# A change to a kernel

A Trainium2 kernel in raw Bass for eight cores. Each change is traced through the code before it is run; then its result is given, and at the end why.

## The inputs

From the reference program:

~~~python
D_MODEL = 1024
BATCH = 1
SEQ = 1024
DEPTH = 1
CHUNK = 64
HEAD_DIM = 64
A_HEADS = 8
A_KV_HEADS = 2
A_GROUP = A_HEADS // A_KV_HEADS
A_WINDOW = 128
A_WINDOW_CHUNKS = A_WINDOW // CHUNK
B_HEADS = 4
Q_BLOCK = 128
C_WIDTH = 512
CONV_WIDTH = 3
D_FF = -(-8 * D_MODEL // (3 * 256)) * 256
A_WIDTH = A_HEADS * HEAD_DIM
B_WIDTH = B_HEADS * 2 * HEAD_DIM
N_BRANCH = 3
SPLIT_SIZES = (A_HEADS * HEAD_DIM, A_KV_HEADS * HEAD_DIM, A_KV_HEADS * HEAD_DIM,
               B_HEADS * 2 * HEAD_DIM, B_HEADS * 2 * HEAD_DIM, B_HEADS * 2 * HEAD_DIM,
               C_WIDTH, C_WIDTH, C_WIDTH)
SPLIT_POINTS = tuple(int(v) for v in np.cumsum(SPLIT_SIZES)[:-1])
IN_WIDTH = sum(SPLIT_SIZES)
ALPHA = (2 * DEPTH) ** 0.25
BETA = (8 * DEPTH) ** -0.25
NEG = -1e30
EPS = 1e-5
kernel_name = 'hybrid_chunk_causal_encoder'
_drawn_inputs = setup_inputs
def setup_inputs(seed: int = 0) -> dict:
    key = jax.random.key(seed)
    ks = jax.random.split(key, 20)
    f32 = jnp.float32
    nrm = lambda k, shape, scale: jax.random.normal(k, shape, f32) * scale
    return {
        'x': nrm(ks[0], (BATCH, SEQ, D_MODEL), 1.0),
        'w_in': nrm(ks[1], (DEPTH, D_MODEL, IN_WIDTH), D_MODEL ** -0.5),
        'sink': nrm(ks[2], (DEPTH, A_HEADS), 0.5),
        'lam_q1': nrm(ks[3], (DEPTH, HEAD_DIM), 0.1),
        'lam_k1': nrm(ks[4], (DEPTH, HEAD_DIM), 0.1),
        'lam_q2': nrm(ks[5], (DEPTH, HEAD_DIM), 0.1),
        'lam_k2': nrm(ks[6], (DEPTH, HEAD_DIM), 0.1),
        'subln_g': 1.0 + nrm(ks[7], (DEPTH, 2 * HEAD_DIM), 0.02),
        'conv_w': nrm(ks[8], (DEPTH, CONV_WIDTH, C_WIDTH), CONV_WIDTH ** -0.5),
        'w_branch': nrm(ks[9], (DEPTH, N_BRANCH, A_WIDTH, D_MODEL), BETA * A_WIDTH ** -0.5),
        'w_gate': nrm(ks[10], (DEPTH, D_MODEL, N_BRANCH * D_MODEL), D_MODEL ** -0.5),
        'b_gate': nrm(ks[11], (DEPTH, N_BRANCH * D_MODEL), 0.01),
        'w_out': nrm(ks[12], (DEPTH, D_MODEL, D_MODEL), BETA * D_MODEL ** -0.5),
        'ln1_g': 1.0 + nrm(ks[13], (DEPTH, D_MODEL), 0.02),
        'ln1_b': nrm(ks[14], (DEPTH, D_MODEL), 0.01),
        'w_ffn_in': nrm(ks[15], (DEPTH, D_MODEL, 2 * D_FF), D_MODEL ** -0.5),
        'w_ffn_down': nrm(ks[16], (DEPTH, D_FF, D_MODEL), BETA * D_FF ** -0.5),
        'ln2_g': 1.0 + nrm(ks[17], (DEPTH, D_MODEL), 0.02),
        'ln2_b': nrm(ks[18], (DEPTH, D_MODEL), 0.01),
    }
def setup_inputs(seed=0):
    import zlib
    import numpy as np
    out = dict(_drawn_inputs(seed))
    spreads = {}
    factors = {'sink': 200.0,
     'lam_q1': 8.0,
     'lam_k1': 8.0,
     'lam_q2': 200.0,
     'lam_k2': 5.06,
     'subln_g': 28.799,
     'b_gate': 8.0,
     'ln1_b': 5.487,
     'ln2_g': 23.878,
     'ln2_b': 48.138}
    for name, (base, spread) in spreads.items():
        noise = np.random.default_rng([zlib.crc32(name.encode()), seed]).standard_normal(out[name].shape)
        drawn = base * np.exp(spread * noise) if base else spread * noise
        out[name] = __import__('jax').numpy.asarray(drawn.astype(out[name].dtype))
    for name, factor in factors.items():
        out[name] = (out[name] * factor).astype(out[name].dtype)
    return out
~~~

## The kernel

This version passes the check below. Parts that the changes do not touch are left out, as marked.

~~~python
import math
import numpy as np
import concourse.bass as bass
from concourse import mybir
from concourse.alu_op_type import AluOpType as ALU
from contextlib import ExitStack
F32 = mybir.dt.float32
F32R = mybir.dt.float32r
BF16 = mybir.dt.bfloat16
ACT = mybir.ActivationFunctionType
CORES = 8
PART = 128
HALF = 512
TOKENS = 1024
OWN = TOKENS // CORES
WIDTH = 1024
KT = WIDTH // PART
CHUNK = 64
CHUNKS = TOKENS // CHUNK
HEAD = 64
A_HEADS = 8
A_GROUP = 4
A_KEYS = 3 * CHUNK
B_HEADS = 4
C_TILES = 4
TAPS = 3
HALO = TAPS - 1
BRANCH_KT = 4
D_FF = 2816
FF_COLS = 256
FF_STEPS = D_FF // FF_COLS
X_PIECES = 4
X_COLS = TOKENS // X_PIECES
FIRST_PIECES = 4
QUARTERS = 4
QUARTER = WIDTH // QUARTERS
PIECES = [range(0, 2), range(2, 3), range(3, 4)]
ALPHA = 2.0 ** 0.25
EPS = 1e-5
LAMBDA_INIT = 0.8 - 0.6 * math.exp(-0.3 * 0)
Q_SCALE = -(HEAD ** -0.5)
RMS_SHIFT = 2.0 ** -20
MASKED = 1e32
COL_QA = 0
COL_KA = A_HEADS * HEAD
COL_QB = COL_KA + 4 * HEAD
COL_KB = COL_QB + HALF
COL_VB = COL_KB + HALF
COL_CB = COL_VB + HALF
COL_CC = COL_CB + HALF
COL_CU = COL_CC + HALF
BLOCK = 2048
RING = 6
SPLIT_BUFFERS = 3
EARLY = 2
MORE = 2
UNITS = [(2, 0), (2, 1), (0, 0), (1, 0), (0, 1), (1, 1)]
class Script:
    def __init__(self):
        self.blocks, self.left, self.split = [], [], []
        self.steps = []
        self.hi_steps, self.lo_steps = 0, 0
        self.hi_buffer, self.hi_before = {}, {}
        self.queue = [(n, None) for n in range(SPLIT_BUFFERS + MORE)]
        self.away = True
        self.write()
        last = len(self.split)
        self.steps = [step for step in self.steps if step[0] not in ("hi", "lo") or step[1] < last]
    def do(self, *steps):
        self.steps += steps
    def his(self, most=RING):
        for _ in range(min(most, len(self.queue))):
            self.hi_buffer[self.hi_steps], self.hi_before[self.hi_steps] = self.queue.pop(0)
            self.steps.append(("hi", self.hi_steps))
            self.hi_steps += 1
    def los(self, most=RING):
        for _ in range(min(most, self.hi_steps - self.lo_steps)):
            self.steps.append(("lo", self.lo_steps))
            self.lo_steps += 1
    def splits(self, most=RING):
        self.his(most)
        self.los()
    def take(self, name, split=True):
        if split:
            self.split.append(len(self.blocks))
        self.blocks.append(name)
    def leave(self, name):
        b = self.blocks.index(name)
        self.left.append(name)
        if b in self.split:
            buffer = self.hi_buffer[self.split.index(b)]
            if buffer < SPLIT_BUFFERS or not self.away:
                self.queue.append((buffer, name))
    def write(self):
        do, take, leave = self.do, self.take, self.leave
        his, los, splits = self.his, self.los, self.splits
        def gate(u, part):
            take(("gate", u, part))
            do(("gate", u, part))
            leave(("gate", u, part))
        def branch(u):
            take(("branch", u))
            do(("branch", u))
            leave(("branch", u))
        def open_gate(u):
            do(("gbias", u), ("sigmoid", u))
        def keys(h, half):
            if h % 2 == half == 0:
                take(("k", h // 2))
            do(("k", h, half))
            if h % 2 == half == 1:
                leave(("k", h // 2))
        def values(part, first, last):
            for j in range(first, last):
                do(("v", part, j))
# ... lines 116 to 135 left out
        for part in range(2):
# ... lines 137 to 146 left out
        for part in range(2):
# ... lines 148 to 255 left out
                    do(("resid", half))
                    if half:
                        do(("resid", 2))
                else:
                    los()
                his(1)
        do(("norm1",), ("x1turn", 0), ("x1turn", 1))
        take(("ffn", 0, 0))
        do(("ffn", 0, 0, 0))
        los(1)
        do(("x1turn", 2), ("x1turn", 3), ("ffn", 0, 0, 1))
        leave(("ffn", 0, 0))
        his(1)
        los(1)
        for i in range(FF_STEPS + 1):
# ... lines 271 to 275 left out
                        leave(("ffn", i, part))
                    if part:
                        do(("act", i))
                    his(1)
                    if i < FF_STEPS - 1 or not part:
                        los(1)
            if i == 0:
                do(("keep",))
            if 1 <= i <= FF_STEPS:
                do(("hturn", i - 1))
            if i == FF_STEPS - 1:
                los(1)
            if 2 <= i < FF_STEPS:
                take(("down", i - 2))
# ... lines 290 to 295 left out
        last = range(FF_STEPS - 2, FF_STEPS)
        for i in last:
            take(("down", i))
        for piece in range(len(PIECES)):
# ... lines 300 to 304 left out
SCRIPT = Script()
BLOCKS = SCRIPT.blocks
AT = {name: n for n, name in enumerate(BLOCKS)}
SPLITS = SCRIPT.split
SPLIT_AT = {n: s for s, n in enumerate(SPLITS)}
RING_GROWS = {AT["branch", 4]: range(RING, RING + EARLY),
# ... lines 311 to 314 left out
    places, before, turns = [], [], []
# ... lines 316 to 320 left out
        n, last = queue.pop(0)
# ... lines 322 to 325 left out
RING_PLACE, RING_BEFORE, RING_TURN = ring_places()
def build_program(nc):
    def given(name, shape):
        return nc.dram_tensor(name, shape, F32, kind="ExternalInput").ap()
# ... lines 330 to 334 left out
    taps = given("taps", [PART, C_TILES, TAPS])
    gate_bias = given("gate_bias", [len(UNITS), HALF])
    lambdas = given("lambdas", [1, 4 * HEAD])
    sink = given("sink", [1, A_HEADS])
    subln_g = given("subln_g", [PART, 1])
    norms = given("norms", [4, WIDTH])
    out = nc.dram_tensor("out", [OWN, WIDTH], F32, kind="ExternalOutput").ap()
    ctx = ExitStack()
    with ctx:
        place = [1152]
        def put(name, shape, dt=F32, at=None):
            size = 2 if dt == BF16 else 4
            for n in shape[1:]:
                size *= n
            at = place if at is None else at
            t = nc.alloc_sbuf_tensor_at(name, shape, dt, offset=at[0])
            at[0] = (at[0] + size + 31) // 32 * 32
            assert at[0] <= 229344, (name, at[0])
            return t
        def over(name, lower, shape, dt=F32):
            return put(name, shape, dt, [lower])
        def sem(name):
            return ctx.enter_context(nc.semaphore(name))
# ... lines 358 to 368 left out
        x_hi = put("x_hi", x_shape, F32R)
# ... lines 370 to 379 left out
        for first, lower, count in ((RING, prob_at, EARLY), (RING + EARLY, values_at, MORE)):
# ... lines 381 to 408 left out
        neg_sink = put("neg_sink", [PART, A_HEADS])
        gain_in = put("gain_in", [PART, 1])
        rms_gain = put("rms_gain", [PART, 1])
        rms_eps = put("rms_eps", [PART, 1])
        ln_eps = put("ln_eps", [PART, 1])
        root_unused = put("root_unused", [PART, 1])
        a_low = put("a_low", [PART, A_HEADS])
        a_den = put("a_den", [PART, A_HEADS])
        a_sink = put("a_sink", [PART, A_HEADS])
        a_sunk = put("a_sunk", [PART, A_HEADS])
        a_inv = put("a_inv", [PART, A_HEADS])
        low = put("low", [PART, B_HEADS, 2])
        den = put("den", [PART, B_HEADS, 2])
# ... lines 422 to 426 left out
        at = [prob_at]
        a_turned = put("a_turned", [PART, A_HEADS, 2, PART], F32, at)
        a_prob = put("a_prob", [PART, A_HEADS, 2 * PART], F32, at)
        at = [prob_at]
# ... lines 431 to 437 left out
        at = [turned_at]
        ka_t = put("ka_t", [PART, A_KEYS], F32, at)
        va_t = put("va_t", [PART, A_KEYS], F32, at)
        a_mix = put("a_mix", [PART, A_HEADS, HEAD], F32, at)
        at = [x_at + piece_size]
        norm_in = put("norm_in", [PART, 4, WIDTH], F32, at)
        yb_hi = put("yb_hi", [PART, BRANCH_KT, PART], F32R, at)
        yb_lo = put("yb_lo", [PART, BRANCH_KT, PART], F32R, at)
        assert at[0] <= x_hi_at
        x_res = over("x_res", bias_at, [PART, WIDTH])
        at = [x_hi_at + piece_size]
        m_hi = put("m_hi", [PART, KT, PART], F32R, at)
        m_lo = put("m_lo", [PART, KT, PART], F32R, at)
        x1 = put("x1", [PART, WIDTH], F32, at)
        x1_hi = put("x1_hi", [PART, KT, PART], F32R, at)
        x1_lo = put("x1_lo", [PART, KT, PART], F32R, at)
        x1_kept = put("x1_kept", [PART, WIDTH], F32, at)
        assert at[0] <= x_end
        at = [turned_at]
# ... lines 457 to 460 left out
        y2 = put("y2", [PART, WIDTH], F32, at)
        stats = [put(f"stats{n}", [PART, QUARTERS, 6], F32, at) for n in range(2)]
        moments = [put(f"moments{n}", [PART, 2], F32, at) for n in range(2)]
        ln_root = [put(f"ln_root{n}", [PART, 1], F32, at) for n in range(2)]
        ln_inv = [put(f"ln_inv{n}", [PART, 1], F32, at) for n in range(2)]
        assert at[0] <= sig_at
        pair = [ctx.enter_context(nc.psum_tensor(f"pair{n}", [PART, WIDTH], F32)) for n in range(4)]
        raw_landed = [sem(f"raw_landed{n}") for n in range(RING + EARLY + MORE)]
        first_landed = [sem(f"first_landed{n}") for n in range(FIRST_PIECES)]
        x_landed = [sem(f"x_landed{n}") for n in range(X_PIECES)]
        hidden_landed = sem("hidden_landed")
        taps_landed = sem("taps_landed")
        small_landed = sem("small_landed")
        bias_landed = [sem(f"bias_landed{n}") for n in range(2)]
        x_res_landed = sem("x_res_landed")
        norm_landed = [sem(f"norm_landed{n}") for n in range(2)]
        out_stored = sem("out_stored")
        made = sem("made")
        block_used = sem("block_used")
        v_summed = sem("v_summed")
# ... lines 481 to 492 left out
        x1_turned = sem("x1_turned")
# ... lines 494 to 515 left out
        rms_rooted = sem("rms_rooted")
        yb_hi_made = sem("yb_hi_made")
        gated = sem("gated")
        m_hi_made = sem("m_hi_made")
        ln_rooted = sem("ln_rooted")
        x1_hi_made = sem("x1_hi_made")
        x1_scaled = sem("x1_scaled")
        silu_made = sem("silu_made")
        h_hi_made = sem("h_hi_made")
        split_lo = sem("split_lo")
        x_lo_made = sem("x_lo_made")
        prepared = sem("prepared")
        biases_made = sem("biases_made")
# ... lines 529 to 548 left out
        residual = sem("residual")
        ln_steps = sem("ln_steps")
        centred = sem("centred")
        normed = sem("normed")
        x1_lo_made = sem("x1_lo_made")
        h_made = sem("h_made")
        h_lo_made = sem("h_lo_made")
        def halves(half):
            return slice(HALF * half, HALF * half + HALF)
        def slot(b):
            return RING_PLACE[b]
        def landed(b):
            return 16 * (RING_TURN[b] - (slot(b) == 0))
        def used(name):
            return SCRIPT.left.index(name) + 1
        def split_parts(s):
            n = BLOCK // (4 if s == 0 else 2)
            return [slice(first, first + n) for first in range(0, BLOCK, n)]
        def parts_split(s, part):
            return sum(len(split_parts(n)) for n in range(s)) + part + 1
        def split_done(name, half):
            s = SPLIT_AT[AT[name]]
            return parts_split(s, (half + 1) * len(split_parts(s)) // 2 - 1)
        def hi_lo(name):
            b = AT[name]
            return w_hi[SCRIPT.hi_buffer[SPLIT_AT[b]]], w_lo[slot(b)]
        gate_sums = pair[1][:, halves(0)]
        def branch_sums(u):
            n, half = ((1, 1), (2, 1), (1, 0), (0, 0), (1, 1), (0, 1))[u]
            return pair[n][:, halves(half)]
        def conv_sums(w, s, c, n_tok):
            if w == s == 0 and c == 1:
                return pair[3][:, 0:n_tok]
            return pair[w][:, HALF * s + 2 * PART * c:HALF * s + 2 * PART * c + n_tok]
        def quarter(q):
            return slice(QUARTER * q, QUARTER * q + QUARTER)
        def piece_columns(piece):
            return slice(QUARTER * PIECES[piece][0], QUARTER * (PIECES[piece][-1] + 1))
        def out_sums(piece):
            return (pair[0][:, halves(0)], pair[0][:, HALF:HALF + QUARTER], pair[1][:, HALF:HALF + QUARTER])[piece]
        def down_sums(piece):
            return (pair[3][:, halves(0)], pair[3][:, HALF:HALF + QUARTER], pair[0][:, 0:QUARTER])[piece]
        def map_rows(m):
            return slice(HEAD * m, HEAD * m + HEAD)
        def qb_sums(g):
            return (pair[2][:, halves(1)], pair[3][:, halves(0)])[g]
        def x1_sums(q):
            return pair[2 + q // 2][:, HALF * (q % 2):HALF * (q % 2) + QUARTER]
        def value_sums(part, j):
            return pair[(3, 0)[part]][:, HALF * (j % 2):HALF * (j % 2) + 2 * PART]
        def f32(ap):
            return ap.bitcast(F32)
        def a_place(n):
            t, v = divmod(n, 2)
            col = HALF * (t // 2) + A_KEYS * (t % 2)
            return pair[2 + v][:, col:col + A_KEYS]
        def a_head(n):
            t, v = divmod(n, 2)
            return A_GROUP * v + t
        block = ctx.enter_context(nc.Block())
        @block.sync
        def _(sp):
            def load_block(b):
                if RING_BEFORE[b] is not None:
                    sp.wait_ge(block_used, used(RING_BEFORE[b]))
                elif RING <= slot(b) < RING + EARLY:
                    sp.wait_ge(b_turned, 6 + 2 * (slot(b) - RING))
                elif b >= RING:
                    sp.wait_ge(b_valued, B_HEADS)
                sp.dma_start(raw[slot(b)][:, :], weights[b]).then_inc(raw_landed[slot(b)], 16)
            def load_x(p):
                sp.dma_start(x_raw[:, p, :, :], x_all[p]).then_inc(x_landed[p], 16)
            def load_norm(n):
                for row in (2 * n, 2 * n + 1):
                    sp.dma_start(norm_in[:, row, :], norms[row:row + 1, :].partition_broadcast(PART))\
                      .then_inc(norm_landed[n], 16)
            for n in range(FIRST_PIECES):
                kts = slice(KT // FIRST_PIECES * n, KT // FIRST_PIECES * (n + 1))
                cols = slice(BLOCK // FIRST_PIECES * n, BLOCK // FIRST_PIECES * (n + 1))
                sp.dma_start(xc[:, kts, :], x_conv[:, kts, :]).then_inc(first_landed[n], 16)
                sp.dma_start(raw[0][:, cols], weights[0][:, cols]).then_inc(first_landed[n], 16)
            for b in range(len(BLOCKS)):
                if b:
                    load_block(b)
                if b == AT["cu", 1]:
                    load_x(0)
                elif b == AT["v", 0]:
                    load_x(1)
                    load_x(2)
                elif b == AT["v", 0] + 1:
                    load_x(3)
                elif b == AT["v", 0] + 2:
                    sp.dma_start(lam_in[:, :, :].rearrange("p a b -> p (a b)"), lambdas.partition_broadcast(PART))\
                      .then_inc(small_landed, 16)
                    sp.dma_start(sink_in[:, :], sink.partition_broadcast(PART)).then_inc(small_landed, 16)
                    sp.dma_start(gain_in[:, :], subln_g).then_inc(small_landed, 16)
                elif b == AT["branch", 5]:
                    sp.wait_ge(b_logits, 2 * B_HEADS)
                    sp.dma_start(x_res[:, :], x_own).then_inc(x_res_landed, 16)
                elif b == AT["out", 0, 0]:
                    sp.wait_ge(v_summed, KT - 1 + 4)
                    load_norm(0)
            load_norm(1)
            for half in range(2):
                sp.wait_ge(normed, QUARTERS + half + 1)
                sp.dma_start(out[:, halves(half)], y2[:, halves(half)]).then_inc(out_stored, 16)
            sp.wait_ge(out_stored, 32)
        @block.gpsimd
        def _(pool):
            pool.iota(bias_b[:, 0:OWN], pattern=[[-1, OWN]], base=0, channel_multiplier=1,
                      allow_small_or_imprecise_dtypes=True).then_inc(made, 1)
            pool.iota(bias_b[:, OWN:TOKENS], pattern=[[CHUNK, CHUNKS - 2], [-1, CHUNK]], base=CHUNK, channel_multiplier=1,
                      allow_small_or_imprecise_dtypes=True).then_inc(made, 1)
            pool.memset(ident[:, :], 0.0).then_inc(made, 1)
            pool.wait_ge(made, 3)
            pool.affine_select(out=ident[:, :], in_=ident[:, :], compare_op=ALU.not_equal, fill=1.0, base=0,
                               pattern=[[-1, PART]], channel_multiplier=1).then_inc(made, 1)
            pool.memset(rms_eps[:, :], EPS * RMS_SHIFT).then_inc(made, 1)
            pool.memset(ln_eps[:, :], EPS).then_inc(made, 1)
            pool.memset(va[:, 1, :], 0.0).then_inc(made, 1)
            pool.wait_ge(x_landed[X_PIECES - 1], 16)
            for u in range(len(UNITS)):
                if u >= 2:
                    pool.wait_ge(gate_biased, u - 1)
                pool.dma_start(unit_bias[u % 2][:, :], gate_bias[u:u + 1, :].partition_broadcast(PART))\
                    .then_inc(bias_landed[u % 2], 16)
        MADE = 7
        @block.scalar
        def _(act):
            act.dma_start(taps_in[:, :, :], taps).then_inc(taps_landed, 16)
            act.dma_start(hidden_in[:, :], hidden.partition_broadcast(PART)).then_inc(hidden_landed, 16)
            for step in SCRIPT.steps:
                k, a = step[0], step[1:]
                if k == "hi":
# ... lines 683 to 690 left out
                    for cols in split_parts(s):
                        act.activation(hi[:, cols], raw[slot(b)][:, cols], ACT.Copy).then_inc(split_hi, 1)
                elif k == "x":
                    p, = a
                    act.wait_ge(x_landed[p], 16)
                    for kts in (slice(0, KT // 2), slice(KT // 2, KT)):
                        act.activation(x_hi[:, p, kts, :], x_raw[:, p, kts, :], ACT.Copy).then_inc(x_hi_made, 1)
                elif k == "conv":
                    w, s = a
# ... lines 700 to 798 left out
                elif k == "bvalue":
                    h, = a
                    act.wait_ge(b_valued, h + 1)
                    act.activation(mixed[:, h, :], pair[1][:, HALF:HALF + PART], ACT.Copy, scale=inv[:, h, 0:1]).then_inc(b_mixed, 1)
                    act.activation(squares[:, :], pair[1][:, HALF:HALF + PART], ACT.Square, scale=inv[:, h, 0:1],
                                   accum_out=square_sum[:, h:h + 1]).then_inc(b_squared, 1)
# ... lines 805 to 807 left out
                elif k == "rms":
                    act.wait_ge(b_squared, B_HEADS)
                    act.activation(rms_root[:, :], square_sum[:, :], ACT.Sqrt, scale=RMS_SHIFT / PART,
                                   bias=rms_eps[:, 0:1]).then_inc(rms_rooted, 1)
                elif k == "ybturn":
                    act.wait_ge(yb_turned, 1)
                    act.activation(yb_hi[:, :, :].rearrange("p t c -> p (t c)"), pair[3][:, HALF:WIDTH], ACT.Copy,
                                   scale=rms_gain[:, 0:1]).then_inc(yb_hi_made, 1)
                elif k == "sigmoid":
                    u, = a
                    act.wait_ge(gate_biased, u + 1)
                    act.activation(sig[u % 3][:, :], sig[u % 3][:, :], ACT.Sigmoid).then_inc(gated, 1)
                elif k == "mturn":
                    g, = a
                    act.wait_ge(m_turned, g + 1)
                    act.activation(m_hi[:, 4 * g:4 * g + 4, :].rearrange("p k c -> p (k c)"), pair[2][:, halves(g)],
                                   ACT.Copy).then_inc(m_hi_made, 1)
                elif k in ("norm1", "norm2"):
                    n = int(k == "norm2")
                    act.wait_ge(ln_steps, 2 * n + 1)
                    act.activation(ln_root[n][:, :], moments[n][:, 1:2], ACT.Sqrt, bias=ln_eps[:, 0:1])\
                       .then_inc(ln_rooted, 1)
                elif k == "x1turn":
                    q, = a
                    act.wait_ge(x1_turned, q + 1)
                    act.activation(x1_hi[:, 2 * q:2 * q + 2, :].rearrange("p k c -> p (k c)"), x1_sums(q), ACT.Copy)\
                       .then_inc(x1_hi_made, 1)
                elif k == "keep":
                    act.wait_ge(normed, QUARTERS)
                    act.activation(x1_kept[:, :], x1[:, :], ACT.Copy, scale=ALPHA).then_inc(x1_scaled, 1)
                elif k == "act":
                    i, = a
                    act.wait_ge(block_used, used(("ffn", i, 1)))
                    if i >= 2:
                        act.wait_ge(h_made, i - 1)
                    act.activation(silu[i % 2][:, :], pair[1][:, HALF * (i % 2):HALF * (i % 2) + FF_COLS], ACT.Silu)\
                       .then_inc(silu_made, 1)
                elif k == "hturn":
# ... lines 846 to 849 left out
                    act.activation(h_hi[i % 3][:, :, :].rearrange("p k c -> p (k c)"),
                                   pair[2][:, HALF * (i % 2):HALF * (i % 2) + FF_COLS], ACT.Copy).then_inc(h_hi_made, 1)
        @block.vector
        def _(dve):
            def flat(t):
                return t.rearrange("p k c -> p (k c)")
            dve.wait_ge(made, 2)
            dve.scalar_tensor_tensor(out=bias_b[:, 0:OWN], in0=bias_b[:, 0:OWN], scalar=-1.0, in1=bias_b[:, 0:OWN],
                                     op0=ALU.mult, op1=ALU.max).then_inc(biases_made, 1)
            dve.wait_ge(hidden_landed, 16)
            dve.tensor_tensor(bias_b[:, OWN:TOKENS].rearrange("p (m c) -> p m c", c=CHUNK),
                              bias_b[:, OWN:TOKENS].rearrange("p (m c) -> p m c", c=CHUNK),
                              hidden_in[:, 2:CHUNKS].rearrange("p (m o) -> p m o", o=1)
                              .to_broadcast([PART, CHUNKS - 2, CHUNK]), ALU.add).then_inc(biases_made, 1)
            dve.wait_ge(biases_made, 2)
            dve.memset(bias_b[0:CHUNK, CHUNK:OWN], MASKED).then_inc(biases_made, 1)
            BIASES = 4 + A_HEADS
            PREPARED = 6
            PIECE_STEPS = [sum(1 + len(quarters) for quarters in PIECES[:n]) for n in range(len(PIECES) + 1)]
            def piece_statistics(n, y, piece):
                dve.wait_ge(residual, PIECE_STEPS[-1] * n + PIECE_STEPS[piece] + 1)
                for q in PIECES[piece]:
                    dve.bn_stats(stats[n][:, q, :], y[:, quarter(q)]).then_inc(residual, 1)
            def layer_norm(n, y, parts, after=None):
                dve.wait_ge(residual, PIECE_STEPS[-1] * (n + 1))
                gain, shift = norm_in[:, 2 * n, :], norm_in[:, 2 * n + 1, :]
                dve.bn_aggr(moments[n][:, :], stats[n][:, :, :].rearrange("p a b -> p (a b)")).then_inc(ln_steps, 1)
                dve.wait_ge(norm_landed[n], 32)
                dve.wait_ge(ln_steps, 2 * n + 1)
                for q in range(parts):
                    cols = slice(WIDTH // parts * q, WIDTH // parts * (q + 1))
                    dve.scalar_tensor_tensor(out=y[:, cols], in0=y[:, cols], scalar=moments[n][:, 0:1], in1=gain[:, cols],
                                             op0=ALU.subtract, op1=ALU.mult).then_inc(centred, 1)
                    if q == 0:
                        dve.wait_ge(ln_rooted, n + 1)
                        dve.reciprocal(ln_inv[n][:, :], ln_root[n][:, :]).then_inc(ln_steps, 1)
                        dve.wait_ge(ln_steps, 2 * n + 2)
                    dve.wait_ge(centred, QUARTERS * n + q + 1)
                    dve.scalar_tensor_tensor(out=y[:, cols], in0=y[:, cols], scalar=ln_inv[n][:, 0:1], in1=shift[:, cols],
                                             op0=ALU.mult, op1=ALU.add).then_inc(normed, 1)
                    if after and q in (1, 2):
                        after(q - 1)
            def x1_low(q):
                dve.wait_ge(x1_hi_made, q + 1)
                dve.tensor_tensor(flat(x1_lo[:, 2 * q:2 * q + 2, :]), x1_sums(q), f32(flat(x1_hi[:, 2 * q:2 * q + 2, :])),
                                  ALU.subtract).then_inc(x1_lo_made, 1)
            for step in SCRIPT.steps:
                k, a = step[0], step[1:]
                if k == "lo":
                    s, = a
                    b = SPLITS[s]
                    hi = w_hi[SCRIPT.hi_buffer[s]]
                    for part, cols in enumerate(split_parts(s)):
                        dve.wait_ge(split_hi, parts_split(s, part))
                        dve.tensor_tensor(w_lo[slot(b)][:, cols], raw[slot(b)][:, cols], f32(hi[:, cols]), ALU.subtract)\
                           .then_inc(split_lo, 1)
                elif k == "x":
                    p, = a
# ... lines 908 to 911 left out
                elif k == "conv":
                    w, s = a
                    tiles = slice(2 * s, 2 * s + 2)
                    if w == 1:
                        dve.wait_ge(block_used, used(("cu", s)))
                        dve.wait_ge(cc_copied, 2 * s + 2)
                        dve.tensor_tensor(z[:, tiles, :],
                                          pair[1][:, halves(s)].rearrange("p (c t) -> p c t", c=2)[:, :, 0:HALO + OWN],
                                          cc_kept[:, tiles, :], ALU.mult).then_inc(z_made, 1)
                        dve.wait_ge(z_made, s + 1)
                        dve.wait_ge(taps_landed, 16)
# ... lines 923 to 1055 left out
                elif k == "merge":
# ... lines 1057 to 1060 left out
                    if u < 2:
                        dve.tensor_tensor(part, branch_sums(u), sig[u % 3][:, :], ALU.mult).then_inc(half_merged, 1)
                    else:
                        dve.tensor_tensor(sig[u % 3][:, :], branch_sums(u), sig[u % 3][:, :], ALU.mult)\
                           .then_inc(branch_gated, 1)
                        dve.wait_ge(branch_gated, u - 1)
                        dve.tensor_tensor(part, part, sig[u % 3][:, :], ALU.add).then_inc(half_merged, 1)
                elif k == "mturn":
                    g, = a
                    dve.wait_ge(m_hi_made, g + 1)
                    dve.tensor_tensor(flat(m_lo[:, 4 * g:4 * g + 4, :]), pair[2][:, halves(g)],
                                      f32(flat(m_hi[:, 4 * g:4 * g + 4, :])), ALU.subtract).then_inc(m_lo_made, 1)
                elif k == "resid":
                    piece, = a
# ... lines 1075 to 1078 left out
                    else:
                        dve.wait_ge(block_used, used(("out", 1, piece // 2)))
                    dve.scalar_tensor_tensor(out=x1[:, cols], in0=x_res[:, cols], scalar=ALPHA, in1=out_sums(piece),
                                             op0=ALU.mult, op1=ALU.add).then_inc(residual, 1)
                    piece_statistics(0, x1, piece)
                elif k == "norm1":
                    layer_norm(0, x1, QUARTERS, x1_low)
                elif k == "x1turn" and a[0] >= 2:
                    x1_low(a[0])
                elif k == "act":
                    i, = a
                    dve.wait_ge(silu_made, i + 1)
                    if i >= 2:
                        dve.wait_ge(h_turned, i - 1)
                    dve.tensor_tensor(h_tok[i % 2][:, :], pair[1][:, HALF * (i % 2) + FF_COLS:HALF * (i % 2) + 2 * FF_COLS],
                                      silu[i % 2][:, :], ALU.mult).then_inc(h_made, 1)
                elif k == "hturn":
                    i, = a
                    dve.wait_ge(h_hi_made, i + 1)
                    dve.tensor_tensor(flat(h_lo[i % 3][:, :, :]), pair[2][:, HALF * (i % 2):HALF * (i % 2) + FF_COLS],
                                      f32(flat(h_hi[i % 3][:, :, :])), ALU.subtract).then_inc(h_lo_made, 1)
                elif k == "norm2":
                    dve.wait_ge(x1_scaled, 1)
                    for piece in range(len(PIECES)):
                        cols = piece_columns(piece)
                        dve.wait_ge(down_summed, piece + 1)
                        dve.tensor_tensor(y2[:, cols], x1_kept[:, cols], down_sums(piece), ALU.add).then_inc(residual, 1)
                        piece_statistics(1, y2, piece)
                    layer_norm(1, y2, 2)
        @block.tensor
        def _(pe):
            def three(sums, stat_hi, stat_lo, mov_hi, mov_lo, first, last):
                pe.matmul(sums, stat_hi, mov_hi, start=first, stop=False)
                pe.matmul(sums, stat_hi, mov_lo, start=False, stop=False)
                return pe.matmul(sums, stat_lo, mov_hi, start=False, stop=last)
            def own_rows(name, sums, hi, lo, kts, first, last, numbers=range(4),
                         pairs_made=None, cols=slice(0, HALF)):
                w_high, w_low = hi_lo(name)
                for n in numbers:
                    kt = kts[n]
                    if n % 2 == 0:
                        pe.wait_ge(split_lo, split_done(name, n // 2))
                        if pairs_made is not None:
                            pe.wait_ge(pairs_made, kt // 2 + 1)
                    mov = slice(HALF * n + cols.start, HALF * n + cols.stop)
                    ins = three(sums, hi[:, kt, 0:OWN], lo[:, kt, 0:OWN], w_high[:, mov], w_low[:, mov], first and n == 0,
                                last and n == len(kts) - 1)
                return ins
            def turn(sums, tiles):
                for n, tile in enumerate(tiles):
                    ins = pe.transpose(sums[:, PART * n:PART * n + PART], tile, ident[:, :])
                return ins
            for step in SCRIPT.steps:
                k, a = step[0], step[1:]
                if k == "conv":
# ... lines 1134 to 1142 left out
                    for c, kt in products:
                        if b == c == 0 and kt % (KT // FIRST_PIECES) == 0:
                            pe.wait_ge(first_landed[kt // (KT // FIRST_PIECES)], 32)
                        col = 2 * PART * kt + PART * c
                        ins = pe.matmul(conv_sums(w, s, c, n_tok), raw[slot(b)][:, col:col + PART], xc[:, kt, tokens],
                                        start=kt == 0, stop=kt == KT - 1)
                    ins.then_inc(block_used, 1)
                elif k == "v":
                    part, j = a
# ... lines 1152 to 1308 left out
                elif k == "branch":
# ... lines 1310 to 1322 left out
                    else:
                        pe.wait_ge(v_copied, 2 * KT)
                    own_rows(("branch", u), branch_sums(u), hi, lo, range(BRANCH_KT), True, True).then_inc(block_used, 1)
                elif k == "mturn":
                    g, = a
# ... lines 1328 to 1331 left out
                elif k == "out":
# ... lines 1333 to 1335 left out
                    for piece in (1, 2) if half else (0,):
                        first = piece_columns(piece).start - HALF * half
                        ins = own_rows(("out", kh, half), out_sums(piece), m_hi, m_lo, range(4 * kh, 4 * kh + 4), kh == 0,
                                       kh == 1, cols=slice(first, first + QUARTER * len(PIECES[piece])))
                        if kh == piece == 1:
                            ins.then_inc(out_summed, 1)
                    ins.then_inc(block_used, 1)
                elif k == "x1turn":
                    q, = a
                    pe.wait_ge(normed, q + 1)
                    pe.wait_ge(m_lo_made, 2)
                    pe.wait_ge(yb_lo_made, 1)
                    turn(x1_sums(q), [x1[:, PART * j:PART * j + PART] for j in range(2 * q, 2 * q + 2)]).then_inc(x1_turned, 1)
                elif k == "ffn":
                    i, s = a[0:2]
                    if i == 0:
                        pe.wait_ge(half_merged, len(UNITS))
                    elif i >= 2:
                        pe.wait_ge(h_made, i - 1)
                    for part in a[2:] or range(2):
                        ins = own_rows(("ffn", i, s), pair[1][:, halves(i % 2)], x1_hi, x1_lo, range(4 * s, 4 * s + 4),
                                       s == 0, s == 1, (2 * part, 2 * part + 1), x1_lo_made if i == 0 else None)
                    if part:
                        ins.then_inc(block_used, 1)
                elif k == "hturn":
                    i, = a
                    pe.wait_ge(h_made, i + 1)
                    if i < 2:
                        pe.wait_ge(x1_lo_made, QUARTERS)
                    else:
                        pe.wait_ge(h_lo_made, i - 1)
                    turn(pair[2][:, HALF * (i % 2):HALF * (i % 2) + FF_COLS],
                         [h_tok[i % 2][:, PART * n:PART * n + PART] for n in range(2)]).then_inc(h_turned, 1)
                elif k == "down":
# ... lines 1370 to 1372 left out
                    pe.wait_ge(h_lo_made, i + 1)
                    pe.wait_ge(split_lo, split_done(name, 1))
                    for piece in pieces:
                        for n in range(2):
# ... lines 1377 to 1379 left out
                        if i == FF_STEPS - 1:
                            ins.then_inc(down_summed, 1)
                    if i < FF_STEPS - 1 and piece == len(PIECES) - 1:
                        ins.then_inc(block_used, 1)
def tall(w, cols):
    return w[:, cols].reshape(KT, PART, -1).transpose(1, 0, 2).reshape(PART, BLOCK)
def wide(w, rows, cols):
    return w[rows, cols].reshape(4, PART, HALF).transpose(1, 0, 2).reshape(PART, BLOCK)
# ... lines 1388 to 1421 left out
def kernel(x, w_in, sink, lam_q1, lam_k1, lam_q2, lam_k2, subln_g, conv_w, w_branch, w_gate, b_gate, w_out, ln1_g, ln1_b,
# ... lines 1423 to 1427 left out
    every = {
        "weights": lay_out_weights(*(np.asarray(w)[0] for w in (w_in, w_branch, w_gate, w_out, w_ffn_in, w_ffn_down))),
        "taps": f(np.asarray(conv_w)[0].reshape(TAPS, C_TILES, PART).transpose(2, 1, 0)),
        "gate_bias": f(np.stack([np.asarray(b_gate)[0].reshape(3, 2, HALF)[n, half] for n, half in UNITS])),
        "lambdas": f(np.concatenate([np.asarray(v) for v in (lam_q1, lam_k1, lam_q2, lam_k2)], axis=1)),
        "sink": f(np.asarray(sink)),
        "subln_g": f(np.asarray(subln_g)[0].reshape(PART, 1)),
        "norms": f(np.concatenate([np.asarray(v) for v in (ln1_g, ln1_b, ln2_g, ln2_b)])),
    }
    by_chunk = tokens.reshape(CHUNKS, CHUNK, WIDTH)
    in_maps = []
    for c in range(CORES):
        order = [2 * c, 2 * c + 1] + [(2 * c - n) % CHUNKS for n in range(1, CHUNKS - 1)]
        mine = by_chunk[order].reshape(X_PIECES, X_COLS, KT, PART).transpose(0, 3, 2, 1)
        own = tokens[OWN * c:OWN * c + OWN]
        before = tokens[OWN * c - HALO:OWN * c] if c else np.zeros((HALO, WIDTH), np.float32)
# ... lines 1444 to 1452 left out
~~~

## The check

Each version is built for the chip and then run in the instruction-level simulator with its race detector on. The run must end, and the outputs must be finite and agree with the reference within bounds. A version can fail by a data race, a semaphore race, a deadlock, NaN or inf, wrong values, a read of memory that it has not written, or a refusal by the build. The simulator fills memory that was never written with NaN and refuses most reads of bytes that still belong to an earlier tile. The race detector takes semaphore waits and drains, with what follows from them, as order. Queue order serves between TensorE's matmuls and transposes, except in the row-tile case below; on another engine it does not order a compute instruction's write after an earlier compute instruction's read, whatever the distance. It also counts as data races, when nothing orders them, two engines on one PSUM bank and 32-partition quadrant, reads included; two matmuls from different row tiles of one tiling mode into one bank and quadrant; and two Pool instructions in which different Q7 cores both read or both write the same 16 partitions, the cores being counted from each operand's start partition. A wait on an engine's compute instruction covers its earlier compute instructions. Most reads of SBUF or PSUM bytes last written under another tensor's name are refused, padding included.

## Change 1, to the kernel above

~~~diff
--- before.py
+++ after.py
@@ -29,6 +29,7 @@
 D_FF = 2816
 FF_COLS = 256
 FF_STEPS = D_FF // FF_COLS
+KEEP_BUSY = 7
 X_PIECES = 4
 X_COLS = TOKENS // X_PIECES
 FIRST_PIECES = 4
@@ -259,7 +260,7 @@
                 else:
                     los()
                 his(1)
-        do(("norm1",), ("x1turn", 0), ("x1turn", 1))
+        do(("busy",), ("norm1",), ("x1turn", 0), ("x1turn", 1))
         take(("ffn", 0, 0))
         do(("ffn", 0, 0, 0))
         los(1)
@@ -279,8 +280,6 @@
                     his(1)
                     if i < FF_STEPS - 1 or not part:
                         los(1)
-            if i == 0:
-                do(("keep",))
             if 1 <= i <= FF_STEPS:
                 do(("hturn", i - 1))
             if i == FF_STEPS - 1:
@@ -338,6 +337,7 @@
     sink = given("sink", [1, A_HEADS])
     subln_g = given("subln_g", [PART, 1])
     norms = given("norms", [4, WIDTH])
+    norm_columns = given("norm_columns", [PART, 2, KT])
     out = nc.dram_tensor("out", [OWN, WIDTH], F32, kind="ExternalOutput").ap()
     ctx = ExitStack()
     with ctx:
@@ -412,6 +412,7 @@
         rms_eps = put("rms_eps", [PART, 1])
         ln_eps = put("ln_eps", [PART, 1])
         root_unused = put("root_unused", [PART, 1])
+        columns_in = put("columns_in", [PART, 2, KT])
         a_low = put("a_low", [PART, A_HEADS])
         a_den = put("a_den", [PART, A_HEADS])
         a_sink = put("a_sink", [PART, A_HEADS])
@@ -443,6 +444,7 @@
         norm_in = put("norm_in", [PART, 4, WIDTH], F32, at)
         yb_hi = put("yb_hi", [PART, BRANCH_KT, PART], F32R, at)
         yb_lo = put("yb_lo", [PART, BRANCH_KT, PART], F32R, at)
+        x1_t = put("x1_t", [PART, KT, PART], F32, at)
         assert at[0] <= x_hi_at
         x_res = over("x_res", bias_at, [PART, WIDTH])
         at = [x_hi_at + piece_size]
@@ -471,6 +473,7 @@
         hidden_landed = sem("hidden_landed")
         taps_landed = sem("taps_landed")
         small_landed = sem("small_landed")
+        columns_landed = sem("columns_landed")
         bias_landed = [sem(f"bias_landed{n}") for n in range(2)]
         x_res_landed = sem("x_res_landed")
         norm_landed = [sem(f"norm_landed{n}") for n in range(2)]
@@ -519,7 +522,9 @@
         m_hi_made = sem("m_hi_made")
         ln_rooted = sem("ln_rooted")
         x1_hi_made = sem("x1_hi_made")
-        x1_scaled = sem("x1_scaled")
+        x1_t_made = sem("x1_t_made")
+        x1_gained = sem("x1_gained")
+        x1_shifted = sem("x1_shifted")
         silu_made = sem("silu_made")
         h_hi_made = sem("h_hi_made")
         split_lo = sem("split_lo")
@@ -642,6 +647,7 @@
                       .then_inc(small_landed, 16)
                     sp.dma_start(sink_in[:, :], sink.partition_broadcast(PART)).then_inc(small_landed, 16)
                     sp.dma_start(gain_in[:, :], subln_g).then_inc(small_landed, 16)
+                    sp.dma_start(columns_in[:, :, :], norm_columns).then_inc(columns_landed, 16)
                 elif b == AT["branch", 5]:
                     sp.wait_ge(b_logits, 2 * B_HEADS)
                     sp.dma_start(x_res[:, :], x_own).then_inc(x_res_landed, 16)
@@ -672,6 +678,11 @@
                     pool.wait_ge(gate_biased, u - 1)
                 pool.dma_start(unit_bias[u % 2][:, :], gate_bias[u:u + 1, :].partition_broadcast(PART))\
                     .then_inc(bias_landed[u % 2], 16)
+            pool.wait_ge(norm_landed[0], 32)
+            pool.wait_ge(normed, QUARTERS)
+            pool.tensor_tensor(x1_kept[:, :], x1[:, :], norm_in[:, 0, :], ALU.mult).then_inc(x1_gained, 1)
+            pool.wait_ge(x1_gained, 1)
+            pool.tensor_tensor(x1_kept[:, :], x1_kept[:, :], norm_in[:, 1, :], ALU.add).then_inc(x1_shifted, 1)
         MADE = 7
         @block.scalar
         def _(act):
@@ -829,12 +840,13 @@
                        .then_inc(ln_rooted, 1)
                 elif k == "x1turn":
                     q, = a
+                    act.wait_ge(columns_landed, 16)
                     act.wait_ge(x1_turned, q + 1)
-                    act.activation(x1_hi[:, 2 * q:2 * q + 2, :].rearrange("p k c -> p (k c)"), x1_sums(q), ACT.Copy)\
-                       .then_inc(x1_hi_made, 1)
-                elif k == "keep":
-                    act.wait_ge(normed, QUARTERS)
-                    act.activation(x1_kept[:, :], x1[:, :], ACT.Copy, scale=ALPHA).then_inc(x1_scaled, 1)
+                    for n in range(2):
+                        kt = 2 * q + n
+                        act.activation(x1_hi[:, kt, :], x1_sums(q)[:, PART * n:PART * n + PART], ACT.Identity,
+                                       scale=columns_in[:, 0, kt:kt + 1], bias=columns_in[:, 1, kt:kt + 1])\
+                           .then_inc(x1_hi_made, 1)
                 elif k == "act":
                     i, = a
                     act.wait_ge(block_used, used(("ffn", i, 1)))
@@ -870,29 +882,42 @@
                 dve.wait_ge(residual, PIECE_STEPS[-1] * n + PIECE_STEPS[piece] + 1)
                 for q in PIECES[piece]:
                     dve.bn_stats(stats[n][:, q, :], y[:, quarter(q)]).then_inc(residual, 1)
-            def layer_norm(n, y, parts, after=None):
+            def moments_made(n):
                 dve.wait_ge(residual, PIECE_STEPS[-1] * (n + 1))
-                gain, shift = norm_in[:, 2 * n, :], norm_in[:, 2 * n + 1, :]
                 dve.bn_aggr(moments[n][:, :], stats[n][:, :, :].rearrange("p a b -> p (a b)")).then_inc(ln_steps, 1)
-                dve.wait_ge(norm_landed[n], 32)
-                dve.wait_ge(ln_steps, 2 * n + 1)
-                for q in range(parts):
-                    cols = slice(WIDTH // parts * q, WIDTH // parts * (q + 1))
-                    dve.scalar_tensor_tensor(out=y[:, cols], in0=y[:, cols], scalar=moments[n][:, 0:1], in1=gain[:, cols],
-                                             op0=ALU.subtract, op1=ALU.mult).then_inc(centred, 1)
-                    if q == 0:
-                        dve.wait_ge(ln_rooted, n + 1)
-                        dve.reciprocal(ln_inv[n][:, :], ln_root[n][:, :]).then_inc(ln_steps, 1)
-                        dve.wait_ge(ln_steps, 2 * n + 2)
-                    dve.wait_ge(centred, QUARTERS * n + q + 1)
-                    dve.scalar_tensor_tensor(out=y[:, cols], in0=y[:, cols], scalar=ln_inv[n][:, 0:1], in1=shift[:, cols],
-                                             op0=ALU.mult, op1=ALU.add).then_inc(normed, 1)
-                    if after and q in (1, 2):
-                        after(q - 1)
+            def root_inverted(n):
+                dve.wait_ge(ln_rooted, n + 1)
+                dve.reciprocal(ln_inv[n][:, :], ln_root[n][:, :]).then_inc(ln_steps, 1)
+                dve.wait_ge(ln_steps, 2 * n + 2)
+            def first_norm():
+                moments_made(0)
+                root_inverted(0)
+                for q in range(QUARTERS):
+                    dve.tensor_scalar(x1[:, quarter(q)], x1[:, quarter(q)], moments[0][:, 0:1], ln_inv[0][:, 0:1],
+                                      ALU.subtract, ALU.mult).then_inc(normed, 1)
             def x1_low(q):
-                dve.wait_ge(x1_hi_made, q + 1)
-                dve.tensor_tensor(flat(x1_lo[:, 2 * q:2 * q + 2, :]), x1_sums(q), f32(flat(x1_hi[:, 2 * q:2 * q + 2, :])),
-                                  ALU.subtract).then_inc(x1_lo_made, 1)
+                dve.wait_ge(columns_landed, 16)
+                dve.wait_ge(x1_hi_made, 2 * q + 2)
+                for n in range(2):
+                    kt = 2 * q + n
+                    dve.tensor_scalar(x1_t[:, kt, :], x1_sums(q)[:, PART * n:PART * n + PART], columns_in[:, 0, kt:kt + 1],
+                                      columns_in[:, 1, kt:kt + 1], ALU.mult, ALU.add).then_inc(x1_t_made, 1)
+                dve.wait_ge(x1_t_made, 2 * q + 2)
+                dve.tensor_tensor(flat(x1_lo[:, 2 * q:2 * q + 2, :]), flat(x1_t[:, 2 * q:2 * q + 2, :]),
+                                  f32(flat(x1_hi[:, 2 * q:2 * q + 2, :])), ALU.subtract).then_inc(x1_lo_made, 1)
+            def second_norm():
+                moments_made(1)
+                dve.wait_ge(norm_landed[1], 32)
+                dve.wait_ge(ln_steps, 3)
+                for half in range(2):
+                    cols = halves(half)
+                    dve.scalar_tensor_tensor(out=y2[:, cols], in0=y2[:, cols], scalar=moments[1][:, 0:1],
+                                             in1=norm_in[:, 2, cols], op0=ALU.subtract, op1=ALU.mult).then_inc(centred, 1)
+                    if half == 0:
+                        root_inverted(1)
+                    dve.wait_ge(centred, half + 1)
+                    dve.scalar_tensor_tensor(out=y2[:, cols], in0=y2[:, cols], scalar=ln_inv[1][:, 0:1],
+                                             in1=norm_in[:, 3, cols], op0=ALU.mult, op1=ALU.add).then_inc(normed, 1)
             for step in SCRIPT.steps:
                 k, a = step[0], step[1:]
                 if k == "lo":
@@ -1082,8 +1107,8 @@
                                              op0=ALU.mult, op1=ALU.add).then_inc(residual, 1)
                     piece_statistics(0, x1, piece)
                 elif k == "norm1":
-                    layer_norm(0, x1, QUARTERS, x1_low)
-                elif k == "x1turn" and a[0] >= 2:
+                    first_norm()
+                elif k == "x1turn":
                     x1_low(a[0])
                 elif k == "act":
                     i, = a
@@ -1098,28 +1123,43 @@
                     dve.tensor_tensor(flat(h_lo[i % 3][:, :, :]), pair[2][:, HALF * (i % 2):HALF * (i % 2) + FF_COLS],
                                       f32(flat(h_hi[i % 3][:, :, :])), ALU.subtract).then_inc(h_lo_made, 1)
                 elif k == "norm2":
-                    dve.wait_ge(x1_scaled, 1)
+                    dve.wait_ge(x1_shifted, 1)
                     for piece in range(len(PIECES)):
                         cols = piece_columns(piece)
                         dve.wait_ge(down_summed, piece + 1)
-                        dve.tensor_tensor(y2[:, cols], x1_kept[:, cols], down_sums(piece), ALU.add).then_inc(residual, 1)
+                        dve.scalar_tensor_tensor(out=y2[:, cols], in0=x1_kept[:, cols], scalar=ALPHA,
+                                                 in1=down_sums(piece), op0=ALU.mult, op1=ALU.add).then_inc(residual, 1)
                         piece_statistics(1, y2, piece)
-                    layer_norm(1, y2, 2)
+                    second_norm()
         @block.tensor
         def _(pe):
             def three(sums, stat_hi, stat_lo, mov_hi, mov_lo, first, last):
                 pe.matmul(sums, stat_hi, mov_hi, start=first, stop=False)
                 pe.matmul(sums, stat_hi, mov_lo, start=False, stop=False)
                 return pe.matmul(sums, stat_lo, mov_hi, start=False, stop=last)
-            def own_rows(name, sums, hi, lo, kts, first, last, numbers=range(4),
-                         pairs_made=None, cols=slice(0, HALF)):
+            def first_rows(s, part):
+                name = ("ffn", 0, s)
+                w_high, w_low = hi_lo(name)
+                pe.wait_ge(split_lo, split_done(name, part))
+                q = 2 * s + part
+                for n in range(2):
+                    kt = 2 * q + n
+                    mov = halves(2 * part + n)
+                    pe.wait_ge(x1_hi_made, kt + 1)
+                    pe.matmul(pair[1][:, halves(0)], x1_hi[:, kt, :], w_high[:, mov], start=kt == 0, stop=False)
+                    pe.matmul(pair[1][:, halves(0)], x1_hi[:, kt, :], w_low[:, mov], start=False, stop=False)
+                pe.wait_ge(x1_lo_made, q + 1)
+                for n in range(2):
+                    kt = 2 * q + n
+                    ins = pe.matmul(pair[1][:, halves(0)], x1_lo[:, kt, :], w_high[:, halves(2 * part + n)], start=False,
+                                    stop=kt == KT - 1)
+                return ins
+            def own_rows(name, sums, hi, lo, kts, first, last, numbers=range(4), cols=slice(0, HALF)):
                 w_high, w_low = hi_lo(name)
                 for n in numbers:
                     kt = kts[n]
                     if n % 2 == 0:
                         pe.wait_ge(split_lo, split_done(name, n // 2))
-                        if pairs_made is not None:
-                            pe.wait_ge(pairs_made, kt // 2 + 1)
                     mov = slice(HALF * n + cols.start, HALF * n + cols.stop)
                     ins = three(sums, hi[:, kt, 0:OWN], lo[:, kt, 0:OWN], w_high[:, mov], w_low[:, mov], first and n == 0,
                                 last and n == len(kts) - 1)
@@ -1340,6 +1380,10 @@
                         if kh == piece == 1:
                             ins.then_inc(out_summed, 1)
                     ins.then_inc(block_used, 1)
+                elif k == "busy":
+                    pe.wait_ge(residual, 1)
+                    for n in range(KEEP_BUSY):
+                        pe.matmul(pair[0][:, halves(0)], x_hi[:, 0, 0, 0:OWN], x_hi[:, 0, 0:2, :], start=True, stop=True)
                 elif k == "x1turn":
                     q, = a
                     pe.wait_ge(normed, q + 1)
@@ -1353,8 +1397,11 @@
                     elif i >= 2:
                         pe.wait_ge(h_made, i - 1)
                     for part in a[2:] or range(2):
-                        ins = own_rows(("ffn", i, s), pair[1][:, halves(i % 2)], x1_hi, x1_lo, range(4 * s, 4 * s + 4),
-                                       s == 0, s == 1, (2 * part, 2 * part + 1), x1_lo_made if i == 0 else None)
+                        if i == 0:
+                            ins = first_rows(s, part)
+                        else:
+                            ins = own_rows(("ffn", i, s), pair[1][:, halves(i % 2)], x1_hi, x1_lo, range(4 * s, 4 * s + 4),
+                                           s == 0, s == 1, (2 * part, 2 * part + 1))
                     if part:
                         ins.then_inc(block_used, 1)
                 elif k == "hturn":
@@ -1432,6 +1479,7 @@
         "lambdas": f(np.concatenate([np.asarray(v) for v in (lam_q1, lam_k1, lam_q2, lam_k2)], axis=1)),
         "sink": f(np.asarray(sink)),
         "subln_g": f(np.asarray(subln_g)[0].reshape(PART, 1)),
+        "norm_columns": f(np.stack([np.asarray(v).reshape(KT, PART).T for v in (ln1_g, ln1_b)], axis=1)),
         "norms": f(np.concatenate([np.asarray(v) for v in (ln1_g, ln1_b, ln2_g, ln2_b)])),
     }
     by_chunk = tokens.reshape(CHUNKS, CHUNK, WIDTH)
~~~

### Trace

1. The diff, hunk by hunk.
 - `KEEP_BUSY = 7`; a `busy` step goes ahead of `norm1`; the `keep` step goes.
 - New DRAM input `norm_columns` [128, 2, 8]; new SBUF `columns_in` (64 bytes per partition); new `x1_t` [128, 8, 128] fp32 after `yb_lo`.
 - Semaphores: `columns_landed`, `x1_t_made`, `x1_gained`, `x1_shifted` added, `x1_scaled` removed (net +3).
 - SP gets one more DMA. Pool gets two `tensor_tensor` into `x1_kept`.
 - ACT `x1turn` becomes two Identity activations with per-partition scale and bias.
 - DVE: `layer_norm` splits into `first_norm` (no gain or shift) and `second_norm`; `x1_low` goes through `x1_t`; `norm2` applies ALPHA.
 - PE: `first_rows` for ffn 0, `busy` matmuls into `pair[0]` first half, `pairs_made` dropped.
 - The host adds `norm_columns`.

2. Space. `x_hi[:, p, kts, :]` with 4 pieces, 8 kts and 256 columns gives 32768 bytes per partition, 8192 per piece. From `x_at + piece_size`: 8192 + 16384 (`norm_in`) + 2048 + 2048 (`yb_hi`, `yb_lo`) + 4096 (`x1_t`) = 32768. Does `assert at[0] <= x_hi_at` hold? `x_raw` itself needs 32768 bytes, so with `x_hi` following it the assert meets equality and passes. The lines naming `x_at` and `x_hi_at` are left out. `columns_in` is 64 bytes; the total cannot be formed.

3. Who used the bytes of `x1_t`? They are the upper half of `x_raw` piece 3, read early by the ACT and DVE splits and possibly by PE if the low parts sit there. The first `x1_t` write waits `x1_hi_made` >= 2; ACT made that after `x1_turned` >= 1; PE's transpose is after all value matmuls in its queue. A wait on an engine's compute instruction covers its earlier compute instructions, so every old reader is ordered. Each q writes kt 2q and 2q+1 whole before the subtraction reads them, so nothing is read under the old name.

4. `busy`. PE writes `pair[0][:, halves(0)]`, which is `out_sums(0)`. Could DVE still be reading it? `pe.wait_ge(residual, 1)`: the first `residual` increment is the `scalar_tensor_tensor` of piece 0, the only printed reader of that sum. DVE may then read `out_sums(1)`, at column 512. A pair is 4 KiB, two banks, so that is the other bank. No conflict.
 - Deadlock? `resid` 0 precedes `busy` in the script, and its wait is on `out` blocks earlier on PE. It closes.
 - Operands: stationary `x_hi[:, 0, 0, 0:OWN]` is [128, 128], moving `x_hi[:, 0, 0:2, :]` is [128, 2, 256], 512 columns into one bank. The free pattern is 3-D against a 2-D output of equal count. Both operands are SBUF and F32R.
 - Is piece 0 still `x_hi`? `m_hi` starts at `x_hi_at + piece_size`, so the printed overlays leave piece 0 alone. The places of the extra `w_hi` buffers are in left-out lines and are not guessed at.
 - Later `down_sums(2)` reuses columns 0:256 from the same PE queue; its start flag is left out. No other engine touches the junk.

5. `first_norm`. `moments_made(0)` waits `residual` 7 (PIECE_STEPS is 3 + 2 + 2), so all `bn_stats` reads of `x1` are over before it is overwritten. `bn_aggr` takes `ln_steps` to 1; ACT roots; `root_inverted(0)` waits `ln_rooted` 1, then the reciprocal brings `ln_steps` to 2 and DVE waits 2. Is the same-engine read of `moments` as a scalar safe? The Trainium skill's Vector page warns that the drain does not protect a [P, 1] statistic; here the path through `ln_rooted` orders it, and `ln_inv` has the wait on 2. Four `normed` increments follow, with (x - mean) * inv in place.

6. Transposes and banks. PE `x1turn` q waits `normed` q+1 and fills `x1_sums(q)`: four different banks of `pair[2]` and `pair[3]`. ACT reads after `x1_turned`. Does DVE read a bank while ACT does? For q = 0 it waits 2, for q = 3 it waits 8: both ACT reads of that q are done. PE's next write there is `hturn` 0, which waits `x1_lo_made` 4; each `x1_lo` instruction follows `x1_t_made` 2q+2, hence the PSUM reads. It closes.

7. Gain and shift. Column kt after the transpose has feature 128 kt + p on partition p. The host's `reshape(KT, PART).T` puts that value at [p, kt]; stacking on axis 1 gives [128, 2, 8], gain then shift. Scale, bias and DVE mult/add match. ACT rounds its affine once, DVE perhaps twice; the low part absorbs a difference near one fp32 ulp. `columns_in` is written only by SP's DMA, and both readers wait 16. Identity is listed on the ScalarE page as a cheap function present in every table set.

8. `first_rows`. s = 0, part 0: q = 0; kt 0 waits `x1_hi_made` 1, kt 1 waits 2, `x1_lo_made` 1. Middle, s = 0, part 1: q = 1, columns 1024 to 2047, waits 3, 4 and 2. Last, s = 1, part 1: q = 3, kt 6 and 7, waits 7, 8 and 4. Start is set once at kt 0, stop on the low product of kt 7. All three products appear per kt. Block columns equal the former `HALF * n`. The transposes between parts use other banks, so the flags of `pair[1]`'s first bank survive. `half_merged` is still awaited. For i >= 1, `own_rows` lacks `pairs_made`, but PE has already waited for every part.
 - Could this order deadlock? ACT and DVE reach `x1turn` 0 and 1 before their later steps, and `x1turn` 2 and 3 precede `ffn` 0 0 1 on every engine. No cycle.

9. Pool. It waits `norm_landed[0]` 32 (two DMAs of 16, full count) and `normed` 4, then multiplies into `x1_kept`, waits `x1_gained`, adds in place. All operands are SBUF, fp32, 128 partitions, so each Q7 core stays on its own rows. Does the write clash with old `x_hi` readers? `normed` comes from DVE after its wait on PE's out blocks, which follow the value matmuls. `x1` has no later writer. The former DVE wait on `norm_landed[0]` is not missed, since DVE no longer reads rows 0 and 1.

10. `norm2`. `x1_shifted` 1 covers both Pool instructions. ALPHA * `x1_kept` + `down_sums` has one PSUM tensor, legal. `second_norm` waits `residual` 14, `ln_steps` 3, `ln_rooted` 2, `ln_steps` 4. `centred` now starts at 0 because the first norm no longer raises it, so half+1 is right. `normed` goes to 5 and 6, matching SP's `QUARTERS + half + 1`.

11. Forecast. No fault is found in the printed lines. The riskiest new access is the `busy` overwrite of `out_sums(0)`, closed by `pe.wait_ge(residual, 1)`; the remaining doubt is its source bytes in `x_hi` piece 0 and the exact fit of `x1_t`. A pass is expected.

Verdict before the run: it passes the check (chance of passing: 87 in 100).

### Result

The version passed the check. It also gave the right result on a Trainium2 chip.

## Why change 1 passed

A near version failed with a data race:

~~~text
PsumBankConflict: PSUM bank conflict (core 0): Activation READ(pair2) and the earlier DVE READ(pair2) both use PSUM bank 4, partitions 0-31, and nothing orders them: the earlier instruction is DVE instruction #223 and engine Activation is only synchronized with DVE instructions through #218.
[cut]
~~~

From that version to this one:

~~~diff
--- before.py
+++ after.py
@@ -898,5 +898,5 @@
             def x1_low(q):
                 dve.wait_ge(columns_landed, 16)
-                dve.wait_ge(x1_turned, q + 1)
+                dve.wait_ge(x1_hi_made, 2 * q + 2)
                 for n in range(2):
                     kt = 2 * q + n
@@ -904,5 +904,4 @@
                                       columns_in[:, 1, kt:kt + 1], ALU.mult, ALU.add).then_inc(x1_t_made, 1)
                 dve.wait_ge(x1_t_made, 2 * q + 2)
-                dve.wait_ge(x1_hi_made, 2 * q + 2)
                 dve.tensor_tensor(flat(x1_lo[:, 2 * q:2 * q + 2, :]), flat(x1_t[:, 2 * q:2 * q + 2, :]),
                                   f32(flat(x1_hi[:, 2 * q:2 * q + 2, :])), ALU.subtract).then_inc(x1_lo_made, 1)
~~~

The easiest place to break was the new pair of readers of `x1_sums(q)`: ACT's two Identity activations, and DVE's two `tensor_scalar` instructions in `x1_low`, which take the sums from PSUM themselves. Both read the same PSUM bank. The line that keeps them apart is `dve.wait_ge(x1_hi_made, 2 * q + 2)`, placed before DVE's first read. Each q gives ACT two increments, so at q = 0 DVE waits for 2 and at q = 3 for 8, when both ACT reads of that q are complete.

The near version waited there only for `x1_turned`, the event that also releases ACT, and waited for `x1_hi_made` just before the subtraction. Its message names an Activation read and an earlier DVE read (#223) of `pair2`, bank 4, with nothing ordering them. That is likely q = 0, whose sums sit in the first bank of `pair[2]`.

The rule comes from the check and the Trainium skill's PSUM page: two engines may not access one bank and 32-partition quadrant at once, reads included. The page measured a ScalarE read against a VectorE read raising the error on trn2. In the other direction, `hturn` 0 refills `pair[2]` only after `x1_lo_made` reaches `QUARTERS`.

The trace in hindsight. The forecast was right. Step 6 decided it: it asked whether DVE reads a bank while ACT does, and closed that with the waits of 2 and 8, the line that the near version placed only after DVE's PSUM reads. The sums recount: 8192 + 16384 + 2048 + 2048 + 4096 = 32768 bytes, `residual` 7 then 14, `normed` 5 and 6. Step 2 rested on the left-out places of `x_raw` and `x_hi`, step 3 on those and on the left-out early readers, step 4 on the left-out extra `w_hi` buffers and the start flag of the `down` products. The pass settles for this build that the assert on `x_hi_at` holds and that the `busy` reads and writes raised no fault; the chip run separately gave the right result.

To carry over. When a change makes a second engine read a PSUM tile directly, check that its wait is on the first reader's completion and stands before the read itself, since two reads of one bank and quadrant also collide.
